# A change to a kernel

A Trainium2 kernel in Tile. Each change is traced through the code before it is run; then its result is given, and at the end why.

## The inputs

From the reference program:

~~~python
D_MODEL = 1024
BATCH = 1
SEQ = 512
DEPTH = 2
GRID_W = 64
CTX_LEN = 256
HG_HEADS = 4
HG_DK = 128
HG_DV = 128
HG_KW = HG_HEADS * HG_DK
HG_W = HG_HEADS * HG_DV
HG_CHUNK = 64
NA_HEADS = 8
NA_HD = 64
NA_W = NA_HEADS * NA_HD
NA_WIN_R = 8
NA_WIN_C = 16
ROPE_THETA = 10000.0
SC_W = 512
SC_K = 3
D_FF = 4 * D_MODEL
N_MOD = 6
EPS = 1e-6
SPLIT_SIZES = (HG_KW, HG_KW, HG_KW, HG_W, HG_W, NA_W, NA_W, NA_W, SC_W, SC_W, SC_W, D_MODEL, D_MODEL, D_MODEL)
PROJ_W = sum(SPLIT_SIZES)
SPLIT_POINTS = tuple(sum(SPLIT_SIZES[:i + 1]) for i in range(len(SPLIT_SIZES) - 1))
kernel_name = "hybrid_hgrn2_natten_shortconv_dit_block"
_drawn_inputs = setup_inputs
def setup_inputs(seed: int = 0) -> dict:
    key = jax.random.key(seed)
    ks = jax.random.split(key, 24)
    def nrm(k, shape, scale):
        return jax.random.normal(k, shape, jnp.float32) * scale
    D = D_MODEL
    return {
        "x": nrm(ks[0], (BATCH, SEQ, D), 1.0),
        "c": nrm(ks[1], (BATCH, D), 1.0),
        "ctx": nrm(ks[2], (BATCH, CTX_LEN, D), 1.0),
        "c_ctx": nrm(ks[3], (D,), 1.0),
        "ada_w": nrm(ks[4], (DEPTH, D, N_MOD * D), 0.25 * D ** -0.5),
        "ada_b": nrm(ks[5], (DEPTH, N_MOD * D), 0.02),
        "norm1_w": 1.0 + nrm(ks[6], (DEPTH, D), 0.02),
        "norm2_w": 1.0 + nrm(ks[7], (DEPTH, D), 0.02),
        "w_in": nrm(ks[8], (DEPTH, D, PROJ_W), D ** -0.5),
        "hgrn_lb_logits": nrm(ks[9], (2, DEPTH, HG_KW), 0.5),
        "hgrn_onorm_w": 1.0 + nrm(ks[10], (DEPTH, HG_DV), 0.02),
        "q_norm_w": 1.0 + nrm(ks[11], (DEPTH, NA_HD), 0.02),
        "k_norm_w": 1.0 + nrm(ks[12], (DEPTH, NA_HD), 0.02),
        "natten_rpb": nrm(ks[13], (DEPTH, NA_HEADS, 2 * NA_WIN_R - 1, 2 * NA_WIN_C - 1), 0.1),
        "conv_w": nrm(ks[14], (DEPTH, SC_K, SC_W), SC_K ** -0.5),
        "w_branch_a": nrm(ks[15], (DEPTH, HG_W, D), HG_W ** -0.5),
        "w_branch_b": nrm(ks[16], (DEPTH, NA_W, D), NA_W ** -0.5),
        "w_branch_c": nrm(ks[17], (DEPTH, SC_W, D), SC_W ** -0.5),
        "w_out": nrm(ks[18], (DEPTH, D, D), D ** -0.5),
        "mlp_w1": nrm(ks[19], (DEPTH, D, D_FF), D ** -0.5),
        "mlp_w2": nrm(ks[20], (DEPTH, D_FF, D), D_FF ** -0.5),
    }
def setup_inputs(seed=0):
    import zlib
    import numpy as np
    out = dict(_drawn_inputs(seed))
    spreads = {}
    factors = {'ctx': 6.855,
     'c_ctx': 5.131,
     'norm1_w': 8.0,
     'norm2_w': 47.03,
     'hgrn_lb_logits': 200.0,
     'hgrn_onorm_w': 200.0,
     'q_norm_w': 121.578,
     'k_norm_w': 163.383,
     'natten_rpb': 200.0,
     'w_branch_b': 3.238}
    for name, (base, spread) in spreads.items():
        noise = np.random.default_rng([zlib.crc32(name.encode()), seed]).standard_normal(out[name].shape)
        drawn = base * np.exp(spread * noise) if base else spread * noise
        out[name] = __import__('jax').numpy.asarray(drawn.astype(out[name].dtype))
    for name, factor in factors.items():
        out[name] = (out[name] * factor).astype(out[name].dtype)
    return out
~~~

## The kernel

This version passes the check below. Parts that the changes do not touch are left out, as marked.

~~~python
import numpy as np
import concourse.bass as bass
from concourse import mybir
F32 = mybir.dt.float32
F32R = mybir.dt.float32r
I32 = mybir.dt.int32
U8 = mybir.dt.uint8
AF = mybir.ActivationFunctionType
ALU = mybir.AluOpType
P = 128
D = 1024
T, TL, TC = 768, 512, 256
DEPTH = 2
NEG = -1.0e30
EPS = 1e-6
OFF = dict(q=0, ff=512, fb=1024, i=1536, g=2048, nq=2560, nk=3072, nv=3584,
           cb=4096, cc=4608, cx=5120, ga=5632, gb=6656, gc=7680)
def slab_plan():
    plan = []
    for l in range(DEPTH):
        def fm(name, f0, k0=0):
            plan.append((name, l, k0, 8, f0, 128))
        def tm(f0):
            plan.append(("w_in", l, 0, 4, f0, 256))
            plan.append(("w_in", l, 512, 4, f0, 256))
        for g in range(2):
            tm(OFF["i"] + 256 * g)
        for h in range(4):
            for s in ("q", "ff", "fb", "g"):
                fm("w_in", OFF[s] + 128 * h)
        for hf in range(2):
            tm(OFF["nq"] + 256 * hf)
            tm(OFF["nk"] + 256 * hf)
            for b in range(2):
                fm("w_in", OFF["nv"] + 256 * hf + 128 * b)
        for j in range(4):
            for s in ("cc", "cx", "cb"):
                fm("w_in", OFF[s] + 128 * j)
        for br, gt in (("w_branch_c", "gc"), ("w_branch_a", "ga")):
            for jp in range(4):
                for jj in range(2):
                    fm("w_in", OFF[gt] + 128 * (2 * jp + jj))
                plan.append((br, l, 0, 4, 256 * jp, 256))
        for j in range(8):
            fm("w_in", OFF["gb"] + 128 * j)
        for jp in range(4):
            plan.append(("w_branch_b", l, 0, 4, 256 * jp, 256))
        for j in range(8):
            fm("w_out", 128 * j)
        for e in range(4):
            for f in range(8):
                fm("mlp_w1", 1024 * e + 128 * f)
            for f in range(8):
                fm("mlp_w2", 128 * f, 1024 * e)
    return plan
class Build:
    def __init__(self, tc, a, dbg=None):
        self.tc, self.nc, self.a = tc, tc.nc, a
        self.dbg = dbg
    def run(self):
        tc, nc = self.tc, self.nc
        with tc.tile_pool(name="sb", bufs=1) as sb, \
                tc.tile_pool(name="ps", bufs=1, space=bass.MemoryType.PSUM) as ps, \
                tc.tile_pool(name="dr", bufs=1, space=bass.MemoryType.DRAM) as dr:
            self.sb, self.ps, self.dr = sb, ps, dr
            self.S = [None] * 16
            self.Hh = [sb.tile([P, T], F32R, name=f"Hh{i}") for i in range(8)]
            self.Hl = [sb.tile([P, T], F32R, name=f"Hl{i}") for i in range(8)]
            self.consts()
            self.plan = slab_plan()
            self.ndma = self.nprep = self.nuse = 0
            self.raws, self.preps, self.stream = {}, {}, None
            self.body()
    def cst(self, name, shape, dt=F32):
        t = self.sb.tile(list(shape), dt, name="c_" + name)
        self.nc.sync.dma_start(out=t, in_=self.a[name])
        return t
    def consts(self):
        nc, sb = self.nc, self.sb
        cc = sb.tile([P, 8, 2], F32, name="c_cc")
        nc.sync.dma_start(out=cc, in_=self.a["cc"])
        self.X = (11, 12, 13, 2)
        self.new(*self.X)
        for j in range(8):
            (nc.sync if j % 2 else nc.scalar).dma_start(out=self.xb(j), in_=self.a["xT"][j])
        self.ones = sb.tile([P, P], F32, name="ones")
        nc.vector.memset(self.ones, 1.0)
        self.adas = sb.tile([P, 256], F32, name="adas")
        sg = sb.tile([P, 8, 2], F32, name="sg_c")
        nc.scalar.activation(sg, cc, AF.Sigmoid)
        self.sc = sb.tile([P, 8, 32], F32, name="sc")
        nc.vector.memset(self.sc, 0.0)
        nc.vector.tensor_tensor(self.sc[:, :, 0:2], cc, sg, op=ALU.mult)
        self.adab = self.cst("adab", [P, DEPTH, 6, 8])
        self.nw = self.cst("nw", [P, 2, DEPTH, 8])
        self.ident = self.cst("ident", [P, P])
        self.mod = [sb.tile([P, 6, 8, 2], F32, name=f"mod{l}") for l in range(DEPTH)]
        self.A = [[sb.tile([P, 8, 2], F32, name=f"A{l}_{n}") for n in range(2)] for l in range(DEPTH)]
    def consts2(self):
        nc, sb = self.nc, self.sb
        self.lbl = self.cst("lbl", [P, 2, DEPTH, 4])
        self.onw = self.cst("onw", [P, DEPTH])
        self.qkw = self.cst("qkw", [P, 2, DEPTH, 64])
        self.rope = self.cst("rope", [P, 2, 4, 64])
        self.cw = self.cst("cw", [P, DEPTH, 3, 4])
        mf = self.raw("maskf")
        nc.sync.dma_start(out=mf[:, 0:960], in_=self.a["mask"])
        self.mask = sb.tile([P, 5, 192], U8, name="mask")
        nc.vector.tensor_copy(self.mask[:, :, :].rearrange("p a b -> p (a b)"), mf[:, 0:960])
        m = sb.tile([P, 2, 4], F32, name="lb_m")
        nc.vector.tensor_tensor(m, self.lbl[:, :, 0, :], self.lbl[:, :, 1, :], op=ALU.max)
        e = sb.tile([P, 2, DEPTH, 4], F32, name="lb_e")
        for d in range(DEPTH):
            nc.vector.tensor_tensor(e[:, :, d, :], self.lbl[:, :, d, :], m, op=ALU.subtract)
        nc.scalar.activation(e, e, AF.Exp)
        nc.vector.tensor_tensor(m, e[:, :, 0, :], e[:, :, 1, :], op=ALU.add)
        nc.vector.reciprocal(m, m)
        self.lb = sb.tile([P, 2, 4], F32, name="lb")
        self.omlb = sb.tile([P, 2, 4], F32, name="omlb")
        nc.vector.tensor_tensor(self.lb, e[:, :, 1, :], m, op=ALU.mult)
        nc.vector.tensor_tensor(self.omlb, e[:, :, 0, :], m, op=ALU.mult)
        self.bias = []
        for i in range(2):
            t = sb.tile([P, 1152], F32, name=f"bias{i}")
            nc.vector.memset(t[:, 896:1152], 0.0)
            self.bias.append(t)
        self.cwq = [sb.tile([P, 2, 4, 64], F32, name=f"cwq{i}") for i in range(2)]
    def xb(self, j):
        return self.S[self.X[j // 2]][:, (j % 2) * T:(j % 2) * T + T]
    def new(self, *slots, dt=F32):
        for i in slots:
            self.S[i] = self.sb.tile([P, 1536], dt, tag=f"S{i}", bufs=1, name=f"S{i}")
    def half(self, s, i):
        return self.S[s][:, i * T:(i + 1) * T]
    def pm(self, name):
        return self.ps.tile([P, 512], F32, tag="m", bufs=4, name=name)
    def pc(self):
        return self.ps.tile([P, 256], F32, tag="pc", bufs=2, name="pc")
    def raw(self, name):
        return self.sb.tile([P, 1024], F32, tag="raw", bufs=3, name=name)
    def dma_slab(self):
        n = self.ndma
        if n >= len(self.plan):
            return
        self.ndma += 1
        t = self.raw(f"raw{n}")
        self.nc.sync.dma_start(out=t, in_=self.a["w"][n])
        self.raws[n] = t
    def prep_slab(self):
        n = self.nprep
        if n >= len(self.plan):
            return
        self.nprep += 1
        while self.ndma <= n:
            self.dma_slab()
        r = self.raws.pop(n)
        hi = self.sb.tile([P, 1024], F32R, tag="wh", bufs=2, name=f"wh{n}")
        lo = self.sb.tile([P, 1024], F32R, tag="wl", bufs=2, name=f"wl{n}")
        self.nc.scalar.activation(hi, r, AF.Copy)
        self.nc.vector.tensor_tensor(lo, r, hi, op=ALU.subtract)
        self.preps[n] = (hi, lo)
    def next_w(self, want, l):
        n = self.nuse
        self.nuse += 1
        assert self.plan[n][0] == want and self.plan[n][1] == l, (n, self.plan[n], want, l)
        while self.nprep <= min(n + 1, len(self.plan) - 1):
            self.prep_slab()
        while self.ndma <= min(n + 3, len(self.plan) - 1):
            self.dma_slab()
        if self.stream is not None:
            next(self.stream, None)
        return self.preps.pop(n)
    def fm(self, w, hi, lo, nk, ctx, f0=0, nf=128):
        nc = self.nc
        wh, wl = w
        pl = self.ps.tile([P, 512], F32, tag="pl", bufs=2, name="pl")
        pc = self.pc() if ctx else None
        for k in range(nk):
            s = slice(k * nf + f0, k * nf + f0 + 128)
            for i, (W, X) in enumerate(((wh, hi(k)), (wh, lo(k)), (wl, hi(k)))):
                st, sp = k == 0 and i == 0, k == nk - 1 and i == 2
                nc.tensor.matmul(pl, lhsT=W[:, s], rhs=X[:, 0:512], start=st, stop=sp)
                if ctx:
                    nc.tensor.matmul(pc, lhsT=W[:, s], rhs=X[:, 512:768], start=st, stop=sp)
        out = [(pl, 0, 512)]
        if ctx:
            out.append((pc, 512, 256))
        return out
    def fm_in(self, l, ctx):
        w = self.next_w("w_in", l)
        return self.fm(w, lambda k: self.Hh[k], lambda k: self.Hl[k], 8, ctx)
    def tm_in(self, l, ctx):
        nc = self.nc
        ws = [self.next_w("w_in", l) for _ in range(2)]
        o = {}
        for grp in (((4, 5),) if ctx else ()) + ((0, 1, 2, 3),):
            for t in grp:
                o[t] = (self.ps.tile([P, 512], F32, tag="pl", bufs=2, name="tp")[:, 0:256] if t % 4 < 2 else self.pc())
            for piece in range(2):
                wh, wl = ws[piece]
                for t in grp:
                    for k4 in range(4):
                        k = piece * 4 + k4
                        for i, (X, W) in enumerate(((self.Hh[k], wh), (self.Hl[k], wh), (self.Hh[k], wl))):
                            nc.tensor.matmul(o[t], lhsT=X[:, t * 128:t * 128 + 128],
                                             rhs=W[:, k4 * 256:k4 * 256 + 256],
                                             start=piece == 0 and k4 == 0 and i == 0,
                                             stop=piece == 1 and k4 == 3 and i == 2)
        return o
    def ada_stream(self, todo, ring=None):
        todo = [(l, m, k) for l, m in todo for k in range(8)]
        ahead = {}
        for i in range(len(todo) + 1):
            if i < len(todo):
                l, m, k = todo[i]
                if ring:
                    self.new(ring[i % len(ring)])
                    r = self.S[ring[i % len(ring)]][:, 0:1024]
                else:
                    r = self.raw(f"ada{l}_{m}_{k}")
                self.nc.sync.dma_start(out=r, in_=self.a["ada_w"][l, k * P:(k + 1) * P, m * D:(m + 1) * D])
                ahead[i] = r
            if i > 0:
                self.ada(*todo[i - 1], ahead.pop(i - 1))
            yield
    def ada(self, l, m, k, r):
        nc = self.nc
        mp = self.pc()
        for g in range(4):
            nc.tensor.matmul(mp[32 * g:32 * g + 32, 0:256], lhsT=self.sc[:, k, :],
                             rhs=r[:, g * 256:(g + 1) * 256], start=True, stop=True,
                             tile_position=(0, 32 * g))
        sb = self.adas
        if k == 0:
            nc.vector.tensor_copy(sb, mp)
        else:
            nc.vector.tensor_tensor(sb, mp, sb, op=ALU.add)
        if k < 7:
            return
        tp = self.pm("adat")
        for jj in range(2):
            nc.tensor.transpose(tp[:, jj * P:(jj + 1) * P], sb[:, jj * P:(jj + 1) * P], self.ident)
        src = tp[:, 0:256].rearrange("p (j g r) -> p g j r", j=2, g=4)[:, :, :, 0:2]
        dst = self.mod[l][:, m, :, :].rearrange("p (g j) r -> p g j r", j=2)
        ab = self.adab[:, l, m, :].rearrange("p (g j) -> p g j", j=2).unsqueeze(3).broadcast_to([P, 4, 2, 2])
        nc.vector.tensor_tensor(dst, src, ab, op=ALU.add)
        if m in (1, 4):
            n = 0 if m == 1 else 1
            w = self.nw[:, n, l, :].unsqueeze(2).broadcast_to([P, 8, 2])
            nc.vector.scalar_tensor_tensor(out=self.A[l][n], in0=self.mod[l][:, m, :, :], scalar=1.0, in1=w,
                                           op0=ALU.add, op1=ALU.mult)
    def rsqrt(self, y, v, t):
        nc = self.nc
        nc.vector.tensor_scalar(out=y.bitcast(I32), in0=v.bitcast(I32), scalar1=1, scalar2=None,
                                op0=ALU.logical_shift_right)
        nc.vector.tensor_scalar(out=y.bitcast(I32), in0=y.bitcast(I32), scalar1=-1, scalar2=0x5F3759DF,
                                op0=ALU.mult, op1=ALU.add)
        nc.vector.tensor_scalar(out=v, in0=v, scalar1=-0.5, scalar2=None, op0=ALU.mult)
        for _ in range(3):
            nc.vector.tensor_tensor(t, y, y, op=ALU.mult)
            nc.vector.tensor_tensor(t, t, v, op=ALU.mult)
            nc.vector.scalar_tensor_tensor(out=y, in0=t, scalar=1.5, in1=y, op0=ALU.add, op1=ALU.mult)
    def stat(self, n, name):
        return [self.sb.tile([P, n], F32, tag=f"st{i}_{n}", bufs=2, name=f"{name}{i}")[:, :] for i in range(3)]
    def norm_stat(self, toks):
        nc = self.nc
        TT = toks[-1][0] + toks[-1][1]
        nt = TT // P
        self.new(14, 15, 3)
        acc = self.half(14, 0)[:, :TT]
        sq = [self.half(14, 1)[:, :TT], self.half(15, 0)[:, :TT]]
        dg = self.half(15, 1)
        for j in range(8):
            if j == 0:
                nc.scalar.activation(acc, self.xb(0)[:, :TT], AF.Square)
            else:
                nc.scalar.activation(sq[j % 2], self.xb(j)[:, :TT], AF.Square)
                nc.vector.tensor_tensor(acc, acc, sq[j % 2], op=ALU.add)
        ms = self.pm("nms")
        for t in range(nt):
            nc.tensor.matmul(ms[:, 2 * t:2 * t + 2], lhsT=acc[:, t * P:(t + 1) * P], rhs=self.ones[:, 0:2],
                             start=True, stop=True)
        y, v, tt = self.stat(nt, "nst")
        nc.vector.tensor_scalar(out=v, in0=ms[:, 0:2 * nt].rearrange("p (t two) -> p t two", two=2)[:, :, 0],
                                scalar1=1.0 / D, scalar2=EPS, op0=ALU.mult, op1=ALU.add)
        self.rsqrt(y, v, tt)
        bc = []
        for (t0, n_, r) in toks:
            b = self.pm("nbc")
            for t in range(t0 // P, (t0 + n_) // P):
                nc.vector.tensor_scalar(out=dg[:, t * P:(t + 1) * P], in0=self.ident, scalar1=y[:, t:t + 1],
                                        scalar2=None, op0=ALU.mult)
                o = t * P - t0
                nc.tensor.matmul(b[:, o:o + P], lhsT=self.ones, rhs=dg[:, t * P:(t + 1) * P], start=True, stop=True)
            bc.append(b)
        return bc
    def norm(self, l, n, toks, bc):
        nc = self.nc
        if l == 0 and n == 0:
            self.new(4, 5, 6, 7)
            tmp = [self.half(i, j) for i in (4, 5, 6, 7) for j in (0, 1)]
        else:
            tmp = [self.half(3, 0), self.half(3, 1)]
        mA, mB = self.A[l][n], self.mod[l][:, 3 * n, :, :]
        for (t0, n_, r), b in reversed(list(zip(toks, bc))):
            for j in range(8):
                s = slice(t0, t0 + n_)
                tm = tmp[j % len(tmp)][:, s]
                nc.vector.scalar_tensor_tensor(out=tm, in0=self.xb(j)[:, s], scalar=mA[:, j, r:r + 1], in1=b[:, :n_],
                                               op0=ALU.mult, op1=ALU.mult)
                nc.scalar.activation(self.Hh[j][:, s], tm, AF.Identity, bias=mB[:, j, r:r + 1])
                nc.vector.scalar_tensor_tensor(out=self.Hl[j][:, s], in0=tm, scalar=mB[:, j, r:r + 1],
                                               in1=self.Hh[j][:, s], op0=ALU.add, op1=ALU.subtract)
    def ap(self, t, off, dims):
        a = t[:, :] if not isinstance(t, bass.AP) else t
        return bass.AP(a.tensor, a.offset + off, [a.ap[0]] + [list(d) for d in dims])
    def hgrn_v(self, l):
        self.new(12, 13)
        for g in range(2):
            o = self.tm_in(l, True)
            for t in range(6):
                dst = self.vt(t)[:, g * 256:(g + 1) * 256]
                if t % 2:
                    self.nc.scalar.activation(dst, o[t], AF.Copy)
                else:
                    self.nc.vector.tensor_copy(dst, o[t])
    def vt(self, t):
        return self.S[12 + t // 3][:, (t % 3) * 512:(t % 3) * 512 + 512]
    def hgrn_head(self, l, h, ctx):
        nc = self.nc
        base = 6 * (h % 2)
        self.new(*range(base, base + 6))
        if h % 2 == 0:
            self.new(14 + h // 2)
        s0, s1, s2, s3, s4, s5 = [self.S[base + i] for i in range(6)]
        TQ = T if ctx else TL
        nch = TQ // P
        Q2, K2, G2 = s0, s1, s2
        v3 = lambda t: t[:, :].rearrange("p (d t) -> p d t", d=2)
        q, Dg = s4[:, 0:T], s4[:, T:2 * T]
        sgw, Km = s5[:, 0:T], s5[:, T:2 * T]
        vh = lambda c: self.vt(c)[:, h * P:(h + 1) * P]
        for (p, t0, n) in self.fm_in(l, ctx):
            nc.scalar.activation(Dg[:, t0:t0 + n], p[:, :n], AF.Sigmoid)
# ... lines 345 to 355 left out
        for (p, t0, n) in self.fm_in(l, ctx):
# ... lines 357 to 362 left out
        ats = self.sb.tile([P, 192], F32, tag="ats", bufs=2, name="ats")
# ... lines 364 to 418 left out
        kt, st = s2, s4
# ... lines 420 to 446 left out
        ss, v, tt = self.stat(nch, f"hst{nch}_")
        junk = s1[:, T:T + P]
        for grp in groups:
# ... lines 450 to 462 left out
        for grp in groups:
# ... lines 464 to 470 left out
    def ya(self, h):
        return self.half(14 + h // 2, h % 2)
    def rope_tables(self, l):
        nc = self.nc
        for i in range(2):
            w = self.qkw[:, i, l, :]
            nc.vector.tensor_tensor(self.cwq[i][:, 0, :, :], self.rope[:, 0, :, :],
                                    w.unsqueeze(1).broadcast_to([P, 4, 64]), op=ALU.mult)
            r5 = lambda t: t.rearrange("p t (a b i) -> p t a b i", a=2, b=2)
            w4 = w.rearrange("p (a b i) -> p a b i", a=2, b=2)
            for hf in range(2):
                for ax in range(2):
                    nc.vector.tensor_tensor(
                        r5(self.cwq[i][:, 1, :, :])[:, :, ax, hf, :], r5(self.rope[:, 1, :, :])[:, :, ax, hf, :],
                        w4[:, ax, 1 - hf, :].unsqueeze(1).broadcast_to([P, 4, 16]), op=ALU.mult)
        nc.vector.tensor_scalar(out=self.cwq[0][:, :, :, :], in0=self.cwq[0][:, :, :, :], scalar1=0.125, scalar2=None,
                                op0=ALU.mult)
        self.wctx = []
        for i in range(2):
            t = self.sb.tile([P, 64], F32, tag=f"wctx{i}", bufs=1, name=f"wctx{i}")
            nc.vector.tensor_scalar(out=t, in0=self.qkw[:, i, l, :], scalar1=0.125 if i == 0 else 1.0, scalar2=None,
                                    op0=ALU.mult)
            self.wctx.append(t)
    def na_qk(self, l, i, ctx, zs):
        nc = self.nc
        nt = 6 if ctx else 4
# ... lines 497 to 508 left out
        y, v, tt = self.stat(ng, f"ast{ng}_")
# ... lines 510 to 514 left out
        nc.vector.tensor_tensor(zg, zg, y.unsqueeze(2).broadcast_to([P, ng, 64]), op=ALU.mult)
# ... lines 516 to 569 left out
    def na_proj(self, l, hf, ctx):
        sq, sk, sv = (0, 1, 2) if hf == 0 else (6, 7, 8)
        wq = self.na_qk(l, 0, ctx, sq)
        wk = self.na_qk(l, 1, True, sk)
        self.new(sq)
        self.na_turn(0, ctx, wq, self.S[sq])
        self.new(sv)
        self.na_v(l, self.S[sv])
        self.new(sk)
        self.na_turn(1, True, wk, self.S[sk])
    def bias_load(self, l, hd):
        t = self.bias[hd % 2]
        self.nc.sync.dma_start(out=t[:, 0:896], in_=self.a["bias"][l, hd])
        return t
    YB = (9, 10, 0, 1)
    YC = (11, 12, 13, 2)
    def na_core(self, l, hf, ctx):
        nc = self.nc
        qT, kT, nv = [self.S[i] for i in ((0, 1, 2) if hf == 0 else (6, 7, 8))]
        segs = []
        for b in range(2):
            j = 2 * hf + b
            bias = [self.bias_load(l, 2 * j + pr) for pr in range(2)]
            units = ["B", "C", "D", "AE"] + (["X"] if ctx else [])
            self.new(self.YB[j], dt=F32R)
            yb = (self.half(self.YB[j], 0), self.half(self.YB[j], 1))
            for u in units:
                po = self.pm("av")
                pts = self.na_soft(u, qT, kT, b, bias)
                for pr in range(2):
                    d0 = b * P + pr * 64
                    V = lambda t: nv[:, t * 256 + d0:t * 256 + d0 + 64]
                    PT = pts[pr]
                    out = po[64 * pr:64 * pr + 64, :]
                    kw = dict(tile_position=(0, 64 * pr))
                    if u in "BCD":
                        i = "BCD".index(u)
                        tiles = (i, i + 1, 4, 5)
                        for n, t in enumerate(tiles):
                            nc.tensor.matmul(out[:, 0:128], lhsT=V(t), rhs=PT[:, n * P:(n + 1) * P],
                                             start=n == 0, stop=n == 3, **kw)
                    elif u == "AE":
                        for n, t in ((1, 4), (2, 5)):
                            nc.tensor.matmul(out[:, 0:128], lhsT=V(t), rhs=PT[:, n * P:(n + 1) * P],
                                             start=n == 1, stop=False, **kw)
                        nc.tensor.matmul(out[:, 0:64], lhsT=V(0), rhs=PT[:, 0:64], start=False, stop=False, **kw)
                        nc.tensor.matmul(out[:, 64:128], lhsT=V(3), rhs=PT[:, 64:128], start=False, stop=True, **kw)
                    else:
                        for n, t in ((0, 4), (1, 5)):
                            nc.tensor.matmul(out[:, 0:256], lhsT=V(t), rhs=PT[:, n * 256:(n + 1) * 256],
                                             start=n == 0, stop=n == 1, **kw)
                for y, lo in ((yb[0], False), (yb[1], True)):
                    g = lambda yy, f: yy[:, 0:TL].rearrange("p (r c) -> p r c", c=64)[:, :, f:f + 16]
                    if u in "BCD":
                        f = lambda yy: g(yy, 8 + 16 * "BCD".index(u))
                        src = po[:, 0:128].rearrange("p (r c) -> p r c", c=16)
                    elif u == "AE":
                        f = lambda yy: self.ap(yy, 0, [(56, 2), (64, 8), (1, 8)])
                        src = po[:, 0:128].rearrange("p (h r c) -> p h r c", h=2, c=8)
                    else:
                        f = lambda yy: yy[:, TL:T]
                        src = po[:, 0:256]
                    if not lo:
                        nc.scalar.activation(f(y), src, AF.Copy)
                    else:
                        nc.vector.tensor_tensor(f(y), src, f(yb[0]), op=ALU.subtract)
    def na_soft(self, u, qT, kT, b, bias):
        nc, sb = self.nc, self.sb
        nm = 4 if u == "X" else 2
        mx = sb.tile([P, 4], F32, tag="mx", bufs=2, name="mx")
        sm = sb.tile([P, 4], F32, tag="sm", bufs=2, name="sm")
        dg = sb.tile([P, 4, P], F32, tag="adg", bufs=1, name="adg")
        pbs = []
        for pr in range(2):
# ... lines 644 to 647 left out
            pb = sb.tile([P, 512], F32, tag="pb", bufs=2, name="pb")
# ... lines 649 to 686 left out
        for pr in range(2):
# ... lines 688 to 700 left out
            PT = sb.tile([P, 512], F32, tag="PT", bufs=2, name="PT")
# ... lines 702 to 710 left out
        self.new(self.YC[j], dt=F32R)
        c, y = self.half(3, 0), self.half(3, 1)
        w = lambda t: self.cw[:, l, t, j:j + 1]
        for (p, t0, n) in self.fm_in(l, ctx):
            nc.scalar.activation(c[:, t0:t0 + n], p[:, :n], AF.Copy)
        for (p, t0, n) in self.fm_in(l, ctx):
# ... lines 717 to 723 left out
        hi, lo = self.half(self.YC[j], 0), self.half(self.YC[j], 1)
        for (p, t0, n) in self.fm_in(l, ctx):
# ... lines 726 to 729 left out
    MIX = (4, 5, 6, 7)
    def mix(self, j):
        return self.half(self.MIX[j // 2], j % 2)
    def gate(self, l, ctx, dst):
        for (p, t0, n) in self.fm_in(l, ctx):
            self.nc.scalar.activation(dst[:, t0:t0 + n], p[:, :n], AF.Sigmoid)
    def branch(self, l, w, Y, jj, ctx):
        return self.fm(w, lambda k: self.half(Y[k], 0), lambda k: self.half(Y[k], 1), 4, ctx,
                       f0=128 * jj, nf=256)
    def merge(self, l, ctx):
        nc = self.nc
        TQ = T if ctx else TL
        for br in ("c", "a"):
# ... lines 743 to 748 left out
            for jp in range(4):
# ... lines 750 to 756 left out
                for jj in range(2):
                    m = self.mix(2 * jp + jj)
                    for (p, t0, n) in self.branch(l, w, self.YC, jj, ctx):
                        s = slice(t0, t0 + n)
                        if br == "c":
                            nc.vector.tensor_tensor(m[:, s], p[:, :n], sg[jj][:, s], op=ALU.mult)
                        else:
                            nc.vector.tensor_tensor(sg[jj][:, s], p[:, :n], sg[jj][:, s], op=ALU.mult)
                            nc.vector.tensor_tensor(m[:, s], m[:, s], sg[jj][:, s], op=ALU.add)
        G = (14, 15, 3, 8)
        self.new(*G)
        for j in range(8):
            self.gate(l, ctx, self.half(G[j // 2], j % 2))
        for jp in range(4):
            w = self.next_w("w_branch_b", l)
            for jj in range(2):
                j = 2 * jp + jj
                m, sg = self.mix(j), self.half(G[j // 2], j % 2)
                for (p, t0, n) in self.branch(l, w, self.YB, jj, ctx):
                    s = slice(t0, t0 + n)
                    nc.vector.tensor_tensor(sg[:, s], p[:, :n], sg[:, s], op=ALU.mult)
                    nc.vector.tensor_tensor(m[:, s], m[:, s], sg[:, s], op=ALU.add)
                    nc.scalar.activation(self.Hh[j][:, s], m[:, s], AF.Copy)
                    nc.vector.tensor_tensor(self.Hl[j][:, s], m[:, s], self.Hh[j][:, s], op=ALU.subtract)
    def residual(self, l, m, j, outs):
        nc = self.nc
        for (p, t0, n) in outs:
            x = self.xb(j)[:, t0:t0 + n]
            r = 0 if t0 == 0 else 1
            nc.vector.scalar_tensor_tensor(out=x, in0=p[:, :n], scalar=self.mod[l][:, m, j, r:r + 1], in1=x,
                                           op0=ALU.mult, op1=ALU.add)
    def body(self):
        nc = self.nc
        src = self.a["xT"]
        allt = [(0, TL, 0), (TL, TC, 1)]
        bc = self.norm_stat(allt)
        for _ in self.ada_stream([(0, 1), (0, 0)], (0, 1, 4, 5, 6, 7, 8, 9, 10)):
            pass
        for l in range(DEPTH):
            ctx = l < DEPTH - 1
            TQ = T if ctx else TL
            outt = allt if ctx else allt[:1]
            if l > 0:
                bc = self.norm_stat(allt)
            if l == 0:
                self.prep_slab()
                self.prep_slab()
            self.norm(l, 0, allt, bc)
            if l == 0:
                self.consts2()
                self.stream = self.ada_stream([(0, m) for m in (2, 4, 3, 5)])
            if l > 0:
                src = self.dr.tile([8, P, TL], F32, name="xs")
                for j in range(8):
                    nc.sync.dma_start(out=src[j], in_=self.xb(j)[:, :TL])
            self.rope_tables(l)
            self.hgrn_v(l)
            for h in range(4):
                self.hgrn_head(l, h, ctx)
            self.na_proj(l, 0, ctx)
            self.na_core(l, 0, ctx)
            self.na_proj(l, 1, ctx)
            self.na_core(l, 1, ctx)
            for j in range(4):
                self.conv(l, j, ctx)
            self.merge(l, ctx)
            self.new(*self.X)
            for j in range(8):
                nc.sync.dma_start(out=self.xb(j)[:, :TQ], in_=src[j][:, :TQ])
            for j in range(8):
                w = self.next_w("w_out", l)
                outs = self.fm(w, lambda k: self.Hh[k], lambda k: self.Hl[k], 8, ctx)
                self.residual(l, 2, j, outs)
            self.norm(l, 1, outt, self.norm_stat(outt))
            if l == 0:
                self.stream = self.ada_stream([(1, m) for m in (1, 0, 2, 4, 3, 5)])
            self.mlp(l, ctx)
        for j in range(8):
            nc.sync.dma_start(out=self.a["out"][j], in_=self.xb(j)[:, :TL])
    FF = (0, 1, 4, 5, 6, 7, 8, 9, 10, 3, 14, 15)
    def mlp(self, l, ctx):
        nc = self.nc
        TQ = T if ctx else TL
        for e in range(4):
            ff = [self.FF[(8 * e + f) % 12] for f in range(8)]
            for f in range(8):
                self.new(ff[f], dt=F32R)
                hi, lo = self.half(ff[f], 0), self.half(ff[f], 1)
                w = self.next_w("mlp_w1", l)
                outs = self.fm(w, lambda k: self.Hh[k], lambda k: self.Hl[k], 8, ctx)
                r = self.bias[f % 2]
                for (p, t0, n) in outs:
                    s = slice(t0, t0 + n)
                    nc.scalar.activation(r[:, s], p[:, :n], AF.Relu)
                    nc.vector.tensor_tensor(r[:, s], r[:, s], r[:, s], op=ALU.mult)
                    nc.scalar.activation(hi[:, s], r[:, s], AF.Copy)
                    nc.vector.tensor_tensor(lo[:, s], r[:, s], hi[:, s], op=ALU.subtract)
            for j in range(8):
                w = self.next_w("mlp_w2", l)
                outs = self.fm(w, lambda k: self.half(ff[k], 0), lambda k: self.half(ff[k], 1), 8, ctx)
                self.residual(l, 5, j, outs)
def _host(inputs):
    g = {k: np.asarray(v) for k, v in inputs.items()}
    f = np.float32
# ... lines 861 to 866 left out
    a["nw"] = np.stack([g["norm1_w"], g["norm2_w"]], 0).reshape(2, DEPTH, 8, P).transpose(3, 0, 1, 2)
    a["ident"] = np.eye(P, dtype=f)
    a["lbl"] = g["hgrn_lb_logits"].reshape(2, DEPTH, 4, P).transpose(3, 0, 1, 2)
    a["onw"] = g["hgrn_onorm_w"].T
    a["qkw"] = np.broadcast_to(np.stack([g["q_norm_w"], g["k_norm_w"]], 0)[None], (P, 2, DEPTH, 64))
    a["cw"] = g["conv_w"].reshape(DEPTH, 3, 4, P).transpose(3, 0, 1, 2)
    t = np.arange(TL)
    pos = np.stack([t // 64, t % 64], -1).astype(f)
    inv = (f(10000.0) ** (-np.arange(0, 32, 2, dtype=f) / f(32))).astype(f)
    ang = (pos[:, :, None] * inv).astype(f)
    cos, sin = np.cos(ang), np.sin(ang)
    C = np.stack([cos, cos], 2).reshape(TL, 64)
    Sg = np.stack([-sin, sin], 2).reshape(TL, 64)
    a["rope"] = np.stack([C, Sg], 0).reshape(2, 4, P, 64).transpose(2, 0, 1, 3)
    s, u = np.arange(32)[:, None], np.arange(32)[None, :]
    ms = [((s // (2 * b)) == (u // (2 * b))) & ((s // b) != (u // b)) for b in (1, 2, 4, 8, 16)]
    ms = np.stack(ms, 1).astype(f)
    a["mask"] = np.tile(ms, (4, 1, 6)).reshape(P, 960)
# ... lines 885 to 896 left out
        parts.append([np.concatenate(v, 1) for v in zip(*per)])
    ae = [tab(np.arange(0, 8), np.arange(0, 16)), tab(np.arange(56, 64), np.arange(48, 64))]
    parts.append([np.concatenate(v, 0) for v in zip(*ae)])
# ... lines 900 to 902 left out
    W = {k: g[k] for k in ("w_in", "w_branch_a", "w_branch_b", "w_branch_c", "w_out", "mlp_w1", "mlp_w2")}
    plan = slab_plan()
    w = np.empty((len(plan), P, 1024), f)
    for n, (name, l, k0, nk, f0, nf) in enumerate(plan):
# ... lines 907 to 909 left out
def kernel(**inputs):
# ... lines 911 to 916 left out
    for name, v in arrays.items():
        feed[f"in_{name}"] = v
        aps[name] = nc.dram_tensor(f"in_{name}", v.shape, mybir.dt.from_np(v.dtype), kind="ExternalInput").ap()
    aps["out"] = nc.dram_tensor("out_0", (8, P, TL), F32, kind="ExternalOutput").ap()
# ... lines 921 to 926 left out
~~~

## The check

Each version is built for the chip and then run in the instruction-level simulator with its race detector on. The run must end, and the outputs must be finite and agree with the reference within bounds. A version can fail by a data race, a semaphore race, a deadlock, NaN or inf, wrong values, a read of memory that it has not written, or a refusal by the build. The simulator fills memory that was never written with NaN and refuses most reads of bytes that still belong to an earlier tile. Tile gives a tile its slot at its first write; tiles of one tag take their slots in the order in which the code first writes them, while other ready work may be reordered; a deadlock over slots is found when the kernel is built. The race detector takes semaphore waits and drains, with what follows from them, as order. Queue order serves between TensorE's matmuls and transposes, except in the row-tile case below; on another engine it does not order a compute instruction's write after an earlier compute instruction's read, whatever the distance. It also counts as data races, when nothing orders them, two engines on one PSUM bank and 32-partition quadrant, reads included; two matmuls from different row tiles of one tiling mode into one bank and quadrant; and two Pool instructions in which different Q7 cores both read or both write the same 16 partitions, the cores being counted from each operand's start partition. A wait on an engine's compute instruction covers its earlier compute instructions. Most reads of SBUF or PSUM bytes last written under another tensor's name are refused, padding included.

## Change 1, to the kernel above

~~~diff
--- before.py
+++ after.py
@@ -70,6 +70,7 @@
             self.plan = slab_plan()
             self.ndma = self.nprep = self.nuse = 0
             self.raws, self.preps, self.stream = {}, {}, None
+            self.pending = None
             self.body()
     def cst(self, name, shape, dt=F32):
         t = self.sb.tile(list(shape), dt, name="c_" + name)
@@ -107,6 +108,14 @@
         nc.sync.dma_start(out=mf[:, 0:960], in_=self.a["mask"])
         self.mask = sb.tile([P, 5, 192], U8, name="mask")
         nc.vector.tensor_copy(self.mask[:, :, :].rearrange("p a b -> p (a b)"), mf[:, 0:960])
+        self.bias = []
+        for i in range(2):
+            t = sb.tile([P, 1152], F32, name=f"bias{i}")
+            nc.vector.memset(t[:, 896:1152], 0.0)
+            self.bias.append(t)
+        self.cwq = [sb.tile([P, 2, 4, 64], F32, name=f"cwq{i}") for i in range(2)]
+    def lower_bounds(self):
+        nc, sb = self.nc, self.sb
         m = sb.tile([P, 2, 4], F32, name="lb_m")
         nc.vector.tensor_tensor(m, self.lbl[:, :, 0, :], self.lbl[:, :, 1, :], op=ALU.max)
         e = sb.tile([P, 2, DEPTH, 4], F32, name="lb_e")
@@ -119,12 +128,6 @@
         self.omlb = sb.tile([P, 2, 4], F32, name="omlb")
         nc.vector.tensor_tensor(self.lb, e[:, :, 1, :], m, op=ALU.mult)
         nc.vector.tensor_tensor(self.omlb, e[:, :, 0, :], m, op=ALU.mult)
-        self.bias = []
-        for i in range(2):
-            t = sb.tile([P, 1152], F32, name=f"bias{i}")
-            nc.vector.memset(t[:, 896:1152], 0.0)
-            self.bias.append(t)
-        self.cwq = [sb.tile([P, 2, 4, 64], F32, name=f"cwq{i}") for i in range(2)]
     def xb(self, j):
         return self.S[self.X[j // 2]][:, (j % 2) * T:(j % 2) * T + T]
     def new(self, *slots, dt=F32):
@@ -159,7 +162,7 @@
         self.nc.scalar.activation(hi, r, AF.Copy)
         self.nc.vector.tensor_tensor(lo, r, hi, op=ALU.subtract)
         self.preps[n] = (hi, lo)
-    def next_w(self, want, l):
+    def next_w(self, want, l, step=True):
         n = self.nuse
         self.nuse += 1
         assert self.plan[n][0] == want and self.plan[n][1] == l, (n, self.plan[n], want, l)
@@ -167,33 +170,37 @@
             self.prep_slab()
         while self.ndma <= min(n + 3, len(self.plan) - 1):
             self.dma_slab()
-        if self.stream is not None:
+        if step and self.stream is not None:
             next(self.stream, None)
         return self.preps.pop(n)
-    def fm(self, w, hi, lo, nk, ctx, f0=0, nf=128):
+    SEGS = ((0, 512), (512, 256))
+    def fm(self, w, hi, lo, nk, ctx, f0=0, nf=128, segs=None):
         nc = self.nc
         wh, wl = w
-        pl = self.ps.tile([P, 512], F32, tag="pl", bufs=2, name="pl")
-        pc = self.pc() if ctx else None
+        out = []
+        for t0, n in segs or self.SEGS[:2 if ctx else 1]:
+            if n == 512 or (t0, n) == (256, 256):
+                p = self.ps.tile([P, 512], F32, tag="pl", bufs=2, name="pl")[:, :n]
+            else:
+                p = self.pc()
+            out.append((p, t0, n))
         for k in range(nk):
             s = slice(k * nf + f0, k * nf + f0 + 128)
             for i, (W, X) in enumerate(((wh, hi(k)), (wh, lo(k)), (wl, hi(k)))):
                 st, sp = k == 0 and i == 0, k == nk - 1 and i == 2
-                nc.tensor.matmul(pl, lhsT=W[:, s], rhs=X[:, 0:512], start=st, stop=sp)
-                if ctx:
-                    nc.tensor.matmul(pc, lhsT=W[:, s], rhs=X[:, 512:768], start=st, stop=sp)
-        out = [(pl, 0, 512)]
-        if ctx:
-            out.append((pc, 512, 256))
+                for p, t0, n in out:
+                    nc.tensor.matmul(p, lhsT=W[:, s], rhs=X[:, t0:t0 + n], start=st, stop=sp)
         return out
     def fm_in(self, l, ctx):
         w = self.next_w("w_in", l)
         return self.fm(w, lambda k: self.Hh[k], lambda k: self.Hl[k], 8, ctx)
     def tm_in(self, l, ctx):
         nc = self.nc
-        ws = [self.next_w("w_in", l) for _ in range(2)]
+        ws = [self.next_w("w_in", l, i == 0) for i in range(2)]
         o = {}
         for grp in (((4, 5),) if ctx else ()) + ((0, 1, 2, 3),):
+            if grp[0] == 0:
+                self.settle()
             for t in grp:
                 o[t] = (self.ps.tile([P, 512], F32, tag="pl", bufs=2, name="tp")[:, 0:256] if t % 4 < 2 else self.pc())
             for piece in range(2):
@@ -221,17 +228,26 @@
                 self.nc.sync.dma_start(out=r, in_=self.a["ada_w"][l, k * P:(k + 1) * P, m * D:(m + 1) * D])
                 ahead[i] = r
             if i > 0:
-                self.ada(*todo[i - 1], ahead.pop(i - 1))
+                self.ada(*todo[i - 1], ahead.pop(i - 1), ring is not None)
             yield
-    def ada(self, l, m, k, r):
-        nc = self.nc
-        mp = self.pc()
+    def ada(self, l, m, k, r, psum):
+        nc = self.nc
+        if not psum:
+            mp = self.pc()
+        elif k == 0:
+            mp = self.adap = self.ps.tile([P, 512], F32, tag="pl", bufs=2, name="adap")[:, 0:256]
+        else:
+            mp = self.adap
         for g in range(4):
             nc.tensor.matmul(mp[32 * g:32 * g + 32, 0:256], lhsT=self.sc[:, k, :],
-                             rhs=r[:, g * 256:(g + 1) * 256], start=True, stop=True,
+                             rhs=r[:, g * 256:(g + 1) * 256], start=not psum or k == 0, stop=not psum or k == 7,
                              tile_position=(0, 32 * g))
         sb = self.adas
-        if k == 0:
+        if psum and k < 7:
+            return
+        if psum:
+            nc.scalar.activation(sb, mp, AF.Copy)
+        elif k == 0:
             nc.vector.tensor_copy(sb, mp)
         else:
             nc.vector.tensor_tensor(sb, mp, sb, op=ALU.add)
@@ -262,53 +278,51 @@
             nc.vector.scalar_tensor_tensor(out=y, in0=t, scalar=1.5, in1=y, op0=ALU.add, op1=ALU.mult)
     def stat(self, n, name):
         return [self.sb.tile([P, n], F32, tag=f"st{i}_{n}", bufs=2, name=f"{name}{i}")[:, :] for i in range(3)]
-    def norm_stat(self, toks):
-        nc = self.nc
-        TT = toks[-1][0] + toks[-1][1]
-        nt = TT // P
+    def norm_begin(self):
         self.new(14, 15, 3)
-        acc = self.half(14, 0)[:, :TT]
-        sq = [self.half(14, 1)[:, :TT], self.half(15, 0)[:, :TT]]
-        dg = self.half(15, 1)
-        for j in range(8):
-            if j == 0:
-                nc.scalar.activation(acc, self.xb(0)[:, :TT], AF.Square)
-            else:
-                nc.scalar.activation(sq[j % 2], self.xb(j)[:, :TT], AF.Square)
-                nc.vector.tensor_tensor(acc, acc, sq[j % 2], op=ALU.add)
+    def norm_sq(self, j, t0, n):
+        nc = self.nc
+        s = slice(t0, t0 + n)
+        acc = self.half(14, 0)[:, s]
+        if j == 0:
+            nc.scalar.activation(acc, self.xb(0)[:, s], AF.Square)
+        else:
+            sq = (self.half(14, 1), self.half(15, 0))[j % 2][:, s]
+            nc.scalar.activation(sq, self.xb(j)[:, s], AF.Square)
+            nc.vector.tensor_tensor(acc, acc, sq, op=ALU.add)
+    def norm_fin(self, t0, n):
+        nc = self.nc
+        acc, dg = self.half(14, 0)[:, t0:t0 + n], self.half(15, 1)[:, t0:t0 + n]
+        nt = n // P
         ms = self.pm("nms")
         for t in range(nt):
             nc.tensor.matmul(ms[:, 2 * t:2 * t + 2], lhsT=acc[:, t * P:(t + 1) * P], rhs=self.ones[:, 0:2],
                              start=True, stop=True)
-        y, v, tt = self.stat(nt, "nst")
+        y, v, tt = self.stat(nt, f"nst{nt}_")
         nc.vector.tensor_scalar(out=v, in0=ms[:, 0:2 * nt].rearrange("p (t two) -> p t two", two=2)[:, :, 0],
                                 scalar1=1.0 / D, scalar2=EPS, op0=ALU.mult, op1=ALU.add)
         self.rsqrt(y, v, tt)
-        bc = []
-        for (t0, n_, r) in toks:
-            b = self.pm("nbc")
-            for t in range(t0 // P, (t0 + n_) // P):
-                nc.vector.tensor_scalar(out=dg[:, t * P:(t + 1) * P], in0=self.ident, scalar1=y[:, t:t + 1],
-                                        scalar2=None, op0=ALU.mult)
-                o = t * P - t0
-                nc.tensor.matmul(b[:, o:o + P], lhsT=self.ones, rhs=dg[:, t * P:(t + 1) * P], start=True, stop=True)
-            bc.append(b)
-        return bc
-    def norm(self, l, n, toks, bc):
-        nc = self.nc
-        if l == 0 and n == 0:
-            self.new(4, 5, 6, 7)
-            tmp = [self.half(i, j) for i in (4, 5, 6, 7) for j in (0, 1)]
-        else:
-            tmp = [self.half(3, 0), self.half(3, 1)]
+        b = self.pm("nbc")
+        nc.vector.tensor_tensor(dg.rearrange("p (t q) -> p t q", q=P), self.ident[:, :].unsqueeze(1).broadcast_to([P, nt, P]),
+                                y.unsqueeze(2).broadcast_to([P, nt, P]), op=ALU.mult)
+        for t in range(nt):
+            nc.tensor.matmul(b[:, t * P:(t + 1) * P], lhsT=self.ones, rhs=dg[:, t * P:(t + 1) * P], start=True, stop=True)
+        return b
+    def norm_apply(self, l, n, t0, n_, b):
+        nc = self.nc
+        tmp = self.ntmp
+        r = t0 // 512
         mA, mB = self.A[l][n], self.mod[l][:, 3 * n, :, :]
-        for (t0, n_, r), b in reversed(list(zip(toks, bc))):
-            for j in range(8):
-                s = slice(t0, t0 + n_)
-                tm = tmp[j % len(tmp)][:, s]
-                nc.vector.scalar_tensor_tensor(out=tm, in0=self.xb(j)[:, s], scalar=mA[:, j, r:r + 1], in1=b[:, :n_],
-                                               op0=ALU.mult, op1=ALU.mult)
-                nc.scalar.activation(self.Hh[j][:, s], tm, AF.Identity, bias=mB[:, j, r:r + 1])
+        s = slice(t0, t0 + n_)
+        for j in range(8):
+            tm = tmp[j % len(tmp)][:, s]
+            nc.vector.scalar_tensor_tensor(out=tm, in0=self.xb(j)[:, s], scalar=mA[:, j, r:r + 1], in1=b[:, :n_],
+                                           op0=ALU.mult, op1=ALU.mult)
+            nc.scalar.activation(self.Hh[j][:, s], tm, AF.Identity, bias=mB[:, j, r:r + 1])
+            if n_ == 256 or j % 3 == 2:
+                nc.scalar.activation(tm, tm, AF.Identity, bias=mB[:, j, r:r + 1])
+                nc.gpsimd.tensor_tensor(self.Hl[j][:, s], tm, self.Hh[j][:, s], op=ALU.subtract)
+            else:
                 nc.vector.scalar_tensor_tensor(out=self.Hl[j][:, s], in0=tm, scalar=mB[:, j, r:r + 1],
                                                in1=self.Hh[j][:, s], op0=ALU.add, op1=ALU.subtract)
     def ap(self, t, off, dims):
@@ -785,35 +799,38 @@
             r = 0 if t0 == 0 else 1
             nc.vector.scalar_tensor_tensor(out=x, in0=p[:, :n], scalar=self.mod[l][:, m, j, r:r + 1], in1=x,
                                            op0=ALU.mult, op1=ALU.add)
+    NSEG = ((512, 256), (0, 512))
+    LSEG = ((0, 256), (256, 256))
     def body(self):
         nc = self.nc
         src = self.a["xT"]
-        allt = [(0, TL, 0), (TL, TC, 1)]
-        bc = self.norm_stat(allt)
-        for _ in self.ada_stream([(0, 1), (0, 0)], (0, 1, 4, 5, 6, 7, 8, 9, 10)):
-            pass
+        self.norm_begin()
+        for t0, n in self.NSEG:
+            for j in range(8):
+                self.norm_sq(j, t0, n)
+        bc = [self.norm_fin(*sg) for sg in self.NSEG]
+        with self.tc.high_priority():
+            for _ in self.ada_stream([(0, 1), (0, 0)], (0, 1, 8, 9, 10, 6, 7)):
+                pass
+        self.prep_slab()
+        self.prep_slab()
+        self.new(4, 5, 6, 7)
+        self.ntmp = [self.half(i, j) for i in (4, 5, 6, 7) for j in (0, 1)]
+        for sg, b in zip(self.NSEG, bc):
+            self.norm_apply(0, 0, *sg, b)
+        self.consts2()
         for l in range(DEPTH):
             ctx = l < DEPTH - 1
             TQ = T if ctx else TL
-            outt = allt if ctx else allt[:1]
-            if l > 0:
-                bc = self.norm_stat(allt)
             if l == 0:
-                self.prep_slab()
-                self.prep_slab()
-            self.norm(l, 0, allt, bc)
-            if l == 0:
-                self.consts2()
                 self.stream = self.ada_stream([(0, m) for m in (2, 4, 3, 5)])
-            if l > 0:
-                src = self.dr.tile([8, P, TL], F32, name="xs")
-                for j in range(8):
-                    nc.sync.dma_start(out=src[j], in_=self.xb(j)[:, :TL])
             self.rope_tables(l)
             self.hgrn_v(l)
             for h in range(4):
                 self.hgrn_head(l, h, ctx)
             self.na_proj(l, 0, ctx)
+            if l == 0:
+                self.lower_bounds()
             self.na_core(l, 0, ctx)
             self.na_proj(l, 1, ctx)
             self.na_core(l, 1, ctx)
@@ -823,38 +840,77 @@
             self.new(*self.X)
             for j in range(8):
                 nc.sync.dma_start(out=self.xb(j)[:, :TQ], in_=src[j][:, :TQ])
-            for j in range(8):
-                w = self.next_w("w_out", l)
-                outs = self.fm(w, lambda k: self.Hh[k], lambda k: self.Hl[k], 8, ctx)
-                self.residual(l, 2, j, outs)
-            self.norm(l, 1, outt, self.norm_stat(outt))
+            X = (lambda k: self.Hh[k], lambda k: self.Hl[k], 8, ctx)
+            segs = self.NSEG if ctx else self.LSEG
+            self.norm_begin()
+            self.ntmp = [self.half(3, 0), self.half(3, 1)]
+            self.last_products("w_out", l, 2, X, segs, l, 1)
             if l == 0:
                 self.stream = self.ada_stream([(1, m) for m in (1, 0, 2, 4, 3, 5)])
-            self.mlp(l, ctx)
-        for j in range(8):
-            nc.sync.dma_start(out=self.a["out"][j], in_=self.xb(j)[:, :TL])
+                xs = self.dr.tile([8, P, TL], F32, name="xs")
+            self.mlp(l, ctx, segs)
+            if l == 0:
+                src = xs
+                for j in range(8):
+                    nc.sync.dma_start(out=src[j], in_=self.xb(j)[:, :TL])
+    def settle(self):
+        if self.pending:
+            p, self.pending = self.pending, None
+            p()
+    def last_products(self, name, l, m, X, segs, nl, nn):
+        for j in range(6):
+            outs = self.fm(self.next_w(name, l), *X)
+            self.residual(l, m, j, outs)
+            for _, t0, n in outs:
+                self.norm_sq(j, t0, n)
+        ws = [self.next_w(name, l, i == 0) for i in range(2)]
+        for sg in segs:
+            for j in (6, 7):
+                self.residual(l, m, j, self.fm(ws[j - 6], *X, segs=(sg,)))
+                self.norm_sq(j, *sg)
+            if sg is segs[0]:
+                self.norm_apply(nl, nn, *sg, self.norm_fin(*sg))
+        self.pending = lambda: self.norm_apply(nl, nn, *sg, self.norm_fin(*sg))
     FF = (0, 1, 4, 5, 6, 7, 8, 9, 10, 3, 14, 15)
-    def mlp(self, l, ctx):
-        nc = self.nc
-        TQ = T if ctx else TL
+    def square(self, ff, f, outs):
+        nc = self.nc
+        hi, lo = self.half(ff[f], 0), self.half(ff[f], 1)
+        r = self.bias[f % 2]
+        for (p, t0, n) in outs:
+            s = slice(t0, t0 + n)
+            nc.scalar.activation(r[:, s], p[:, :n], AF.Relu)
+            nc.vector.tensor_tensor(r[:, s], r[:, s], r[:, s], op=ALU.mult)
+            nc.scalar.activation(hi[:, s], r[:, s], AF.Copy)
+            nc.vector.tensor_tensor(lo[:, s], r[:, s], hi[:, s], op=ALU.subtract)
+    def mlp(self, l, ctx, segs):
+        nc = self.nc
+        X = (lambda k: self.Hh[k], lambda k: self.Hl[k], 8, ctx)
         for e in range(4):
             ff = [self.FF[(8 * e + f) % 12] for f in range(8)]
-            for f in range(8):
-                self.new(ff[f], dt=F32R)
-                hi, lo = self.half(ff[f], 0), self.half(ff[f], 1)
-                w = self.next_w("mlp_w1", l)
-                outs = self.fm(w, lambda k: self.Hh[k], lambda k: self.Hl[k], 8, ctx)
-                r = self.bias[f % 2]
-                for (p, t0, n) in outs:
-                    s = slice(t0, t0 + n)
-                    nc.scalar.activation(r[:, s], p[:, :n], AF.Relu)
-                    nc.vector.tensor_tensor(r[:, s], r[:, s], r[:, s], op=ALU.mult)
-                    nc.scalar.activation(hi[:, s], r[:, s], AF.Copy)
-                    nc.vector.tensor_tensor(lo[:, s], r[:, s], hi[:, s], op=ALU.subtract)
-            for j in range(8):
-                w = self.next_w("mlp_w2", l)
-                outs = self.fm(w, lambda k: self.half(ff[k], 0), lambda k: self.half(ff[k], 1), 8, ctx)
-                self.residual(l, 5, j, outs)
+            self.new(*ff, dt=F32R)
+            f0 = 0
+            if e == 0:
+                ws = [self.next_w("mlp_w1", l, i == 0) for i in range(2)]
+                for sg in segs:
+                    if sg is segs[1]:
+                        self.settle()
+                    for f0 in range(2):
+                        self.square(ff, f0, self.fm(ws[f0], *X, segs=(sg,)))
+                f0 = 2
+            for f in range(f0, 8):
+                self.square(ff, f, self.fm(self.next_w("mlp_w1", l), *X))
+            Y = (lambda k: self.half(ff[k], 0), lambda k: self.half(ff[k], 1), 8, ctx)
+            if e < 3:
+                for j in range(8):
+                    self.residual(l, 5, j, self.fm(self.next_w("mlp_w2", l), *Y))
+            elif l == 0:
+                self.norm_begin()
+                self.ntmp = [self.half(3, 0), self.half(3, 1)]
+                self.last_products("mlp_w2", l, 5, Y, segs, 1, 0)
+            else:
+                for j in range(8):
+                    self.residual(l, 5, j, self.fm(self.next_w("mlp_w2", l), *Y))
+                    nc.sync.dma_start(out=self.a["out"][j], in_=self.xb(j)[:, :TL])
 def _host(inputs):
     g = {k: np.asarray(v) for k, v in inputs.items()}
     f = np.float32
~~~

### Trace

1. The hunks, in diff order.
 - `self.pending = None` is set in `run`.
 - `bias` and `cwq` stay in `consts2`. The `lb` and `omlb` arithmetic moves to `lower_bounds`.
 - `next_w` gains `step`.
 - `fm` takes `segs`, with a "pl" or "pc" tile per segment.
 - `tm_in` steps the stream once per pair, and calls `settle()` before group (0,1,2,3).
 - `ada` with a ring accumulates over k in one "pl" tile.
 - `norm_stat` and `norm` become `norm_begin`, `norm_sq`, `norm_fin` and `norm_apply`, the last with some subtractions on Pool.
 - `body` runs the prologue under `high_priority`, uses a ring of seven slots, and moves `lower_bounds` after `na_proj(l, 0)`.
 - `last_products` leaves the second segment's norm in `self.pending`.
 - `mlp` settles in its first pair of slabs.
 - The `xs` save moves to the end of layer 0, and the output DMA to each last residual.

2. `lower_bounds`: who reads `lb` first? `hgrn_head` runs at l=0 before the call, and the lines that would read `lb` are left out. `lbl` itself is loaded in `consts2`. The printed lines do not decide this.

3. `ada` with PSUM accumulation. The todo has 16 entries: (0,1) with k=0..7, then (0,0) with k=0..7. At k=0, four matmuls with start write partitions 0-31, 32-63, 64-95 and 96-127 of one bank. The Trainium skill's PSUM page clears written bits per bank and 32-partition quadrant, so group g=1's start leaves g=0's quadrant alone. For k=1..6 start is False and the sums add. At k=7 stop is set and `nc.scalar.activation(sb, mp, AF.Copy)` reads all 128 partitions, each of them written. The second m takes a new "pl" tile; there are two slots. The four matmuls differ in column tile, not row tile. Closed.

4. The ring (0,1,8,9,10,6,7). At i=7 slot 0 is renewed, while load 0 was consumed at i=1. `ahead` holds at most two entries. The X slots 11,12,13,2 and norm slots 14,15,3 are disjoint from the ring. Slots 6 and 7 are renewed by `self.new(4, 5, 6, 7)` after the last `ada`. Closed.

5. Tag "m" has four slots. The tiles are nms, nbc, nms, nbc, adat, adat. The two nbc tiles live until `norm_apply`, which needs the adat results. Each nms is released after its `tensor_scalar`, so from a free pool two slots remain for the adat tiles. No cycle.

6. `norm_fin`. For (512,256), nt=2: acc is 256 columns and y is [P,2]. The broadcast product writes dg as [P,2,128], and two matmuls fill b[:, 0:256]. For (0,512), nt=4. For `LSEG`, nt=2 twice. The index base moved from absolute t to slice-relative t, and dg is sliced likewise. Consistent. Tag `st{i}_2` may be new, at a few small tiles; the total cannot be formed because some tiles are left out.

7. Pool subtraction: `tm`, `Hh` and `Hl` are all in SBUF at equal partitions, so GpSimd reaches no PSUM. `tm` is first rewritten by ScalarE after `Hh` was made from it, and then holds the biased value. The operand is legal and the value is the wanted one. Tile generates the cross-engine waits.

8. Two `next_w` calls before use. With slabs n and n+1 held, the second call traces `prep_slab` for n+2 while "wh" has two slots. Does this deadlock? The write of wh(n+2) waits for the matmuls on `ws[0]`. Those need slabs n and n+1, which are prepared, and a "pl" or "pc" slot. None of them needs slab n+2. Raw n+4 may wait too, and nothing in the products reads it. Closed.

9. Stream counts. The second stream has 48 entries, so 49 steps. `mlp` at l=0 gives 15 steps for e=0 and 16 each for e=1 and e=2, so 47; e=3 adds 8 before `last_products`. The modulations (1,1) and (1,0) need 17 steps and are complete before `norm_apply(1, 0, ...)` is traced. Closed.

10. `last_products` for "w_out", l=0, segs ((512,256),(0,512)). j=0..5 read all columns of `Hh`. j=6,7 read columns 512:768, then `norm_apply` rewrites only those. Then j=6,7 read columns 0:512, and the rewrite of these is pending. In `mlp`, e=0, f=0,1 read 512:768, then `self.settle()` runs. `self.new(*ff, dt=F32R)` ran first, with ff = 0,1,4,5,6,7,8,9. The pending call reads slots 14, 15, 3 and X = 11,12,13,2, none of them in ff. Here late evaluation is harmless. At l=1, segs ((0,256),(256,256)) give a "pc" and a "pl" tile, with the same result.

11. `last_products("mlp_w2", l, 5, Y, segs, 1, 0)` at l=0, e=3. ff indices 24..31 mod 12 are 0..7, giving slots 0,1,4,5,6,7,8,9; slots 14, 15, 3 are free for `norm_begin`. Segment (512,256) is applied at once. `self.pending` keeps a lambda for (0,512). A lambda looks up `self.xb(j)` only when called. When is that, and what is in `self.S` then?

12. After `mlp`, the `xs` DMAs read `xb(j)` with the old tiles. Layer 1 then runs `rope_tables(1)` and `hgrn_v(1)`. Its first line is `self.new(12, 13)`, which replaces `self.S[12]` and `self.S[13]` with new tiles. Only then comes `self.tm_in(l, True)`. Its first group is (4, 5), using the finished columns 512:768. At group (0,1,2,3), `settle()` calls `norm_apply(1, 0, 0, 512, b)`.

13. In that call, j=0 and 1 read `self.S[11]`, the true residual. For j=2, `xb(2)` is `self.S[self.X[1]][:, 0:768]`, so `self.S[12]`: the new tile. j=3 is its second half, and j=4,5 read the new `self.S[13]`. Has anything written those tiles? The only writers are the `dst = self.vt(t)` copies in `hgrn_v`, traced after `tm_in` returns. So the `scalar_tensor_tensor` with `in0=self.xb(2)[:, 0:512]` reads a tile that has never been written.

14. Does an earlier settle rescue it? `self.settle()` appears only in `tm_in` and in `mlp`'s e=0 block, and no such call lies between `last_products` and `hgrn_v(1)`. In layer 0, `pending` is None at `tm_in`, so nothing shows there. The old version read `xb` in `norm` before `hgrn_v`, which kept the tiles valid.

15. Weighing. The stale-name read in step 13 is certain on every schedule, since it is fixed in the traced code. Even if the new tiles landed on the old bytes, these were last written under another tensor's name, which the check refuses. No slot cycle or bank conflict was found before it. Whether the build or the simulator reports it, its nature is a read of a tile never written. The unseen `lb` use remains undecided. The forecast is a refused read in layer 1's deferred norm.

Verdict before the run: it reads memory that it has not written, or goes out of bounds (chance of passing: 3 in 100).

### Result

The version read memory that it had not written, or went out of bounds.

~~~text
RuntimeError: Attempt to read data for sbuf tensor S12_13424 (id: 927) accessed memory that's potentially conflicting with
  - S12_8350 (line 135, 
~~~

## Trying a fix

Steps 12 and 13 of the trace found this fault. `S12_13424` is the tile renewed by `self.new(12, 13)`; `S12_8350` is, likely, the older `S12` holding the residual. The cut message calls their bytes conflicting. Repair: settle first, renew afterwards; no other renewal precedes a settle harmfully.

~~~diff
--- before.py
+++ after.py
@@ -330,7 +330,8 @@
         return bass.AP(a.tensor, a.offset + off, [a.ap[0]] + [list(d) for d in dims])
     def hgrn_v(self, l):
-        self.new(12, 13)
         for g in range(2):
             o = self.tm_in(l, True)
+            if g == 0:
+                self.new(12, 13)
             for t in range(6):
                 dst = self.vt(t)[:, g * 256:(g + 1) * 256]
~~~

The first `tm_in` settles while `xb(2)` to `xb(5)` still name the residual; the first `vt` write comes later in the trace. The new risk is a slot cycle: the copies of `o[4]` and `o[5]` free both "pl" slots but wait for the old `S13`. The deferred norm that releases it uses tag "m", no "pl", so no cycle closes. Space is unchanged. A hidden race in the Pool or two-slab work remains possible. Chance of passing: 82 in 100.

The patched version gave wrong values.

~~~text
output 0 (1, 512, 1024): relative error 5.396e-01 (under 2e-2 is asked for); farthest at (0, 375, 890): -8580.212890625 for -122.63455200195312
~~~

### A second try, on top of the first

The refused read is gone, so the first cause and its patch stand; a fault that it hid now shows in the values. `residual` picks its modulation by `r = 0 if t0 == 0 else 1`. That held while segments began at 0 or 512. Change 1 adds `LSEG`, and at l=1 `last_products("w_out", ...)` calls `residual` for j=6 and 7 with t0=256. Those main tokens 256 to 511 then take `self.mod[1][:, 2, j, 1:2]`, the context's factor, in features 768 to 1023. The farthest element, token 375 and feature 890, lies there: 890 // 128 is 6. The wrong residual then enters the second norm and the mlp. The repair must give 0 below 512 and 1 from 512, as `norm_apply` already does with `r = t0 // 512`; changing `LSEG` would undo the split.

~~~diff
--- before.py
+++ after.py
@@ -798,5 +798,5 @@
         for (p, t0, n) in outs:
             x = self.xb(j)[:, t0:t0 + n]
-            r = 0 if t0 == 0 else 1
+            r = t0 // 512
             nc.vector.scalar_tensor_tensor(out=x, in0=p[:, :n], scalar=self.mod[l][:, m, j, r:r + 1], in1=x,
                                            op0=ALU.mult, op1=ALU.add)
~~~

With t0 of 0, 256 or 512 the index becomes 0, 0 or 1, so every main token takes the main modulation and the context keeps its own. Every other `residual` call gets t0 of 0 or 512 and is unchanged. No instruction, tile or wait is added, so slots and races stay as in the last run. The remaining risk is another value fault in left-out lines, or one that this large error masked; the printed slices and stream counts show none. Chance of passing: 92 in 100.

The patched version passed the check.

The run confirms both mends together: the refused read stayed away and the values agree; it was not run on a chip. The patch cures both faults and gives up nothing of the change, since the deferral and `LSEG` stay. The first hunk alone gave wrong values, though its run shows that moving `self.new(12, 13)` ends the refusal; the second hunk alone was not run. Binding the `xb` views when `self.pending` is set would be another place to mend, untested.

## Why change 1 failed

The rule that decides the first fault is the check's: most reads of SBUF or PSUM bytes last written under another tensor's name are refused, this `scalar_tensor_tensor`'s among them. The order of renewal and read comes from the code. Before the change, `norm` read `xb` ahead of `hgrn_v`, so none of that norm's lookups came after the renewal.

Harm on a chip is unclear. Tag S12 has one slot of unchanged shape, so the bytes likely still hold the residual, but the dependency on its writes is not tracked under the new name. No chip run shows this.

The second fault's rule is the arithmetic of the kernel before the change, which passed the check: every main token takes column 0 of the modulation, and only context tokens, from 512 on, take column 1. Before the change a nonzero `t0` could only be 512, so the test on zero was enough. The column is fixed when the instruction is built, so a chip would read the wrong one as well.

The trace in hindsight. The forecast was right, by a real cause; steps 11 to 13 decided it.

Step 10 is false: "At l=1, segs ((0,256),(256,256)) give a "pc" and a "pl" tile, with the same result." The tiles are as it says, but the result is not the same, because `residual` derives its modulation index from `t0`. The trace missed this wrong-values fault, which the first try's run laid bare.

Step 2 rested on left-out lines. The patched version keeps `lower_bounds` where change 1 put it and passes, which settles that doubt for the check. It also keeps the Pool branch of step 7, so the passing run supports that step.

To carry over. When a change defers work in a lambda that looks up tiles through a mutable table such as `self.S`, list every `self.new` between creation and call. When new segment bounds reach old code, recompute each index derived from `t0`.
